# A change to a kernel

A Trainium2 kernel in raw Bass. Each change is traced through the code before it is run; then its result is given, and at the end why.

## The inputs

From the reference program:

~~~python
D_MODEL = 1024
BATCH = 1
SEQ = 512
DEPTH = 2
P_DIM = 256
D_FF = 2816
ML_HEADS = 4
ML_QK_DIM = 64
ML_V_DIM = 128
ML_CHUNK = 64
SW_Q_HEADS = 8
SW_KV_HEADS = 2
SW_HEAD_DIM = 64
WINDOW = 128
REL_BUCKETS = 32
REL_MAX_DIST = 128
EPS = 1e-6
ML_QK_W = ML_HEADS * ML_QK_DIM
ML_V_W = ML_HEADS * ML_V_DIM
SW_Q_W = SW_Q_HEADS * SW_HEAD_DIM
SW_KV_W = SW_KV_HEADS * SW_HEAD_DIM
SPLITS = (ML_QK_W, ML_QK_W, ML_V_W, ML_V_W, ML_HEADS, ML_HEADS, SW_Q_W, SW_KV_W, SW_KV_W, D_MODEL, D_MODEL)
D_IN = 2 * ML_QK_W + 2 * ML_V_W + 2 * ML_HEADS + SW_Q_W + 2 * SW_KV_W + 2 * D_MODEL
CHUNK = 128
D_MIX = D_MODEL
GMLP_HEADS = 4
GMLP_HEAD_DIM = 64
GMLP_W = GMLP_HEADS * GMLP_HEAD_DIM
SSD_HEADS = 6
SSD_HEAD_DIM = 64
SSD_W = SSD_HEADS * SSD_HEAD_DIM
SSD_GROUPS = 2
SSD_STATE = 64
SSD_CONV = 4
SSD_XBC = SSD_W + 2 * SSD_GROUPS * SSD_STATE
MLA_HEADS = 6
MLA_NOPE = 64
MLA_ROPE = 32
MLA_V = 64
MLA_W = MLA_HEADS * MLA_V
MLA_Q_RANK = 384
MLA_KV_RANK = 256
ROPE_BASE = 10000.0
def setup_inputs(seed=0):
    out = dict(first_inputs(seed))
    for name, value in second_inputs(seed + 1).items():
        if name != "x":
            out[name + "_2"] = value
    return out
def setup_inputs(seed=0):
    import zlib
    import numpy as np
    out = dict(_drawn_inputs(seed))
    spreads = {}
    factors = {'b_igate': 64.0,
     'q_norm': 6.9,
     'k_norm': 5.016,
     'sinks': 8.0,
     'ple_norm': 3.348,
     'norm_mix_g_2': 3.145,
     'gmlp_v_norm_g_2': 8.0,
     'gmlp_b_s_2': 8.0,
     'ssd_conv_b_2': 3.773,
     'ssd_norm_g_2': 18.49,
     'mla_q_norm_g_2': 8.0,
     'mla_kv_norm_g_2': 8.0,
     'norm_mlp_g_2': 2.956,
     'final_norm_g_2': 7.833,
     'ssd_d_2': 8.0}
    for name, (base, spread) in spreads.items():
        noise = np.random.default_rng([zlib.crc32(name.encode()), seed]).standard_normal(out[name].shape)
        drawn = base * np.exp(spread * noise) if base else spread * noise
        out[name] = __import__('jax').numpy.asarray(drawn.astype(out[name].dtype))
    for name, factor in factors.items():
        out[name] = (out[name] * factor).astype(out[name].dtype)
    return out
~~~

## The kernel

This version passes the check below. Parts that the changes do not touch are left out, as marked.

~~~python
from contextlib import ExitStack
import concourse.bass as bass
from concourse import mybir
F32 = mybir.dt.float32
F32R = mybir.dt.float32r
BF16 = mybir.dt.bfloat16
ALU = mybir.AluOpType
ACT = mybir.ActivationFunctionType
AX = mybir.AxisListType
P = 128
S = 512
D = 1024
KT = D // P
NT = S // P
# ... lines 15 to 30 left out
SSD_H = 6
# ... lines 32 to 52 left out
C_IDENT, C_ROT, C_KEYS, C_BACKK, C_MQS, C_MSQ, C_TRI, C_BACK = [P * n for n in range(8)]
# ... lines 54 to 56 left out
CONSTS = 8 * P
# ... lines 58 to 62 left out
class Block2:
# ... lines 64 to 68 left out
def at(layer, per_layer, const, i=None, step=0):
    e = const if layer is None else layer * per_layer + const
    return e if i is None else e + i * step
def program(nc, a):
    ctx = ExitStack()
    with ctx:
# ... lines 75 to 86 left out
        small = place("small", [P, 64])
        g_first = small[:, 48:48 + KT]
        d_skip_now = place("d_skip_now", [P, 3])
        dt_now = place("dt_now", [SSD_H, 2])
        b_gate_now = place("b_gate_now", [ML_H, 2])
        pick = place("pick", [P, SSD_H], F32R)
# ... lines 93 to 103 left out
        tmp = [tmp_all[:, n, :] for n in range(4)]
# ... lines 105 to 107 left out
        acc = place("acc", [P, S])
        var = place("var", [P, S])
        const = place("const", [P, CONSTS])
        ones = place("ones", [P, P])
# ... lines 112 to 117 left out
        a_col = place("a_col", [P, NT, SSD_H], offset=union + 1024)
        dt_col = place("dt_col", [P, NT, SSD_H], offset=union + 1024 + 96)
# ... lines 120 to 129 left out
        def at_kb(name, kb, shape, dt=F32):
            return place(name, shape, dt, offset=region + int(kb * 1024))
# ... lines 132 to 152 left out
        gate = [at_kb(f"gate{n}", kb, [P, S])
                for n, kb in enumerate((80, 82, 84, 86, 44, 46, 48, 42, 58, 60, 62, 64, 66))] + tmp[0:3]
# ... lines 155 to 171 left out
        cql = at_kb("cql", 58, [P, 3, S], F32R)
        ckh = at_kb("ckh", 64, [P, 2, S], F32R)
        ckl = at_kb("ckl", 68, [P, 2, S], F32R)
        gv_sq = at_kb("gv_sq", 72, [P, 2, S])
        gv_tok = at_kb("gv_tok", 76, [P, NT, 2 * P])
# ... lines 177 to 182 stand in the diff
        sd_w = [at_kb("sd_w0", 77, [P, 1280]), at_kb("sd_w1", 72, [P, 1280])]
        sd_p = [at_kb("sd_p0", 82, [P, 1280]), place("sd_p1", [P, 1280], offset=bias_at + 2048)]
        y_sq = at_kb("y_sq", 77, [P, 3, S])
        c_sq = at_kb("c_sq", 14, [P, 5, S])
        k_rot = at_kb("k_rot", 26, [P, S])
# ... lines 188 to 194 left out
        ident = const[:, C_IDENT:C_IDENT + P]
        mask_qs = const[:, C_MQS:C_MQS + P]
        mask_sq = const[:, C_MSQ:C_MSQ + P]
        tri_st = const[:, C_TRI:C_TRI + P]
        bank = [ctx.enter_context(nc.psum_tensor(f"bank{n}", [P, S], F32)) for n in range(4)]
        mb = ctx.enter_context(nc.psum_tensor("mb", [P, 4, S], F32))
        B4, B5, B6, B7 = (mb[:, n, :] for n in range(4))
        scratch = nc.dram_tensor("toeplitz_rows", [SW_H, P, TOEP], F32, kind="Internal").ap()
        names = """split_done slab_used hi_ready tile_ready tile_evacuated setup_first setup_const setup_rows setup_rel
            setup_read setup_t setup_copied rel_psum toep_row toep_out toep_in consts_ready
            x_final sq_ready ss_ready ss_psum inv_var rstd_ready xl_ready
            silu_done hidden_ready gate_landed gate_split gates_psum gate_pre log1p ml_rows_done rows_split emt_done
            v_turned v_copied c_turned c_copied bc_ready bc_copied w_ready sc_ready p_ready pv_done abs_done
            head_done num_sq ml_ss ml_inv ml_rs ml_bc ml_bc_read mo_done ha_rounded ha_ready
            qk_squared qk_ss qk_read qk_inv qk_rs qk_bc qk_bc_read kk_copied
            lg_ready lg_read mx_ready ex_ready share_ready pn_ready pt_ready pt_copied o_ready o_done
            sig_done mixed_ready p_landed p_turned pt_split sg_done half_read ple_added kr_landed
            gv_squared gv_ss gv_inv gv_rs gv_normed gv_turned gv_copied ws_landed ws_turned ws_copied
# ... lines 213 to 219 stand in the diff
        x_landed = [sem(f"x_landed{t}") for t in range(NT)]
        q_landed = [sem(f"q_landed{n}") for n in range(RAW_SLOTS)]
        raw_landed = [sem(f"raw_landed{n}") for n in range(RAW_SLOTS)]
        s = type("Sems", (), sm)
        def tiles_out(B, L, t, i=None, step=0):
            return at(L, B.tiles, B.base_tile + t + 1 + TILE_BANKS, i, step)
        def tiles_in(B, L, t, i=None, step=0):
            return at(L, B.tiles, B.base_tile + t + 1, i, step)
        def norm_no(B, L, k):
            return at(L, B.norms, B.base_norm + k + 1)
# ... lines 230 to 233 left out
        def _(sp):
# ... lines 235 to 267 left out
            with sp.Fori(0, 2) as L:
# ... lines 269 to 273 left out
                with nc.allow_non_contiguous_dma("eight columns and parameters of a few bytes"):
# ... lines 275 to 277 left out
                    for c, name in ((0, "b_igate"), (1, "b_fgate")):
                        sp.dma_start(b_gate_now[:, c:c + 1], a[name][bass.ds(L, 1), :].rearrange("l h -> h l"))\
                          .then_inc(s.small_landed, 16)
                sp.dma_start(sinks_now[:], a["sinks"][bass.ds(L, 1), :].to_broadcast([P, SW_H])).then_inc(s.small_landed, 16)
# ... lines 282 to 300 left out
            with sp.Fori(0, 2) as L:
                B = Block2
# ... lines 303 to 305 left out
                for u, tile in enumerate(ORDER2):
                    if u == 4:
# ... lines 308 to 310 left out
                        sp.dma_start(bs_now[:], a["gmlp_b_s_2"][bass.ds(L, 1)].rearrange("l (k h) t -> h (l k) t", h=2))\
                          .then_inc(s.small_landed, 16)
                        with nc.allow_non_contiguous_dma("parameters of a few bytes"):
                            for c, name in ((0, "ssd_dt_bias_2"), (1, "ssd_a_log_2")):
                                sp.dma_start(dt_now[:, c:c + 1], a[name][bass.ds(L, 1), :].rearrange("l h -> h l"))\
                                  .then_inc(s.small_landed, 16)
                            for half in range(2):
                                skip = a["ssd_d_2"][bass.ds(L, 1), :].rearrange("l (i two) -> l two i", two=2)[:, half, :]
                                sp.dma_start(d_skip_now[half * 64:half * 64 + 64], skip.to_broadcast([64, 3]))\
                                  .then_inc(s.small_landed, 16)
                    if u == U_DT:
                        with nc.allow_non_contiguous_dma("six columns"):
                            load(B, L, S2_IN + u, part(KT, P, 0, SSD_H), cols(w_in, L, DT_COL, SSD_H))
# ... lines 324 to 329 left out
                with nc.allow_non_contiguous_dma("sixteen columns"):
# ... lines 331 to 367 left out
        def _(gp):
            gp.memset(ones[:], 1.0).then_inc(s.consts_ready, 1)
# ... lines 370 to 377 left out
            gp.tensor_copy(rel_wide[:], rel[:, :, None].to_broadcast([33, SW_H, TOEP_REP])).then_inc(s.consts_ready, 1)
            total = 2 * (B1_SLABS + B2_SLABS)
            with gp.Fori(0, total // SPLIT_SLOTS) as n:
                for j in range(SPLIT_SLOTS):
                    gp.wait_ge(s.hi_ready, n * SPLIT_SLOTS + j + 1)
                    for half in range(2):
                        part = slice(half * (SLAB // 2), (half + 1) * (SLAB // 2))
                        last = gp.tensor_tensor(wl[j][:, part], raw[j % RAW_SLOTS][:, part], wh[j][:, part].bitcast(F32),
                                                ALU.subtract)
                    last.then_inc(s.split_done, 1)
        @block.tensor
        def _(pe):
# ... lines 390 to 424 left out
            def sum_squares(B, L, k):
                pe.wait_ge(s.ss_ready, half_no(B, L, k, 1))
                pe.matmul(B4, ones[:], acc[:], start=True, stop=True).then_inc(s.ss_psum, 1)
# ... lines 428 to 450 left out
            def turn(out, in_, k=P):
                if k == P:
                    return pe.transpose(out, in_, ident)
                return pe.matmul(out, in_, const[0:k, C_IDENT:C_IDENT + k], start=True, stop=True)
            x_banks = [b[:] for b in bank] + [B4, B5, B6, B7]
            pe.wait_ge(s.setup_first, 2 * 16)
            turn(B7[:, 0:KT], rows1[R_FFN1:R_FFN1 + KT, 0, :], KT).then_inc(s.setup_t, 1)
# ... lines 458 to 469 left out
            turn(B4[:, 2 * R1 + 2 * R2:2 * R1 + 2 * R2 + KT], rows3[:], KT).then_inc(s.setup_t, 1)
# ... lines 471 to 511 left out
            def mlstm(L):
                pe.wait_ge(s.setup_const, 2 * 16)
                pe.wait_ge(s.gate_split, at(L, 1, 2))
                pe.wait_ge(s.inv_var, norm_no(Block1, L, 1))
# ... lines 516 to 539 left out
                def minus_m(pair):
# ... lines 541 to 549 left out
                    else:
                        pe.matmul(B4, sel4[:], var[0:ML_H, :], start=True, stop=True).then_inc(s.bc_ready, 1)
# ... lines 552 to 573 left out
                for pair in range(2):
# ... lines 575 to 583 left out
                    if pair:
                        for j in range(NT):
                            for h in range(ML_H):
                                o = ML_OFF[j]
                                last = pe.matmul(B5[32 * h:32 * h + 32, j * P:S], ones[:, 0:32], ml_p[h][:, o:o + S - j * P],
# ... lines 589 to 593 left out
                for h in range(ML_H):
                    last = pe.matmul(B7[32 * h:32 * h + 32, :], ones[:, 0:32], tmp[h][:], start=True, stop=True)
# ... lines 596 to 616 left out
            def swa(L):
                pe.wait_ge(s.qk_squared, at(L, 1, 1))
                for u, sel in ((0, C_SEL0), (4, C_SELK), (1, C_SEL), (2, C_SEL), (3, C_SEL)):
                    r = 32 * (u % 4)
                    last = pe.matmul(B6[r:r + 32, :], const[:, sel:sel + 32], qk_sq[:, u, :], start=u < 4, stop=u > 0)
# ... lines 622 to 625 left out
                for h in range(ML_H):
                    rows = slice(32 * h, 32 * h + 32)
                    pe.matmul(mb[:, h, :], const[rows, C_IDENT + 32 * h:C_IDENT + 32 * h + 1].to_broadcast([32, P]), acc[rows, :],
                              start=True, stop=True).then_inc(s.ml_bc, 1)
                gate_unit(L, 8)
                def root_broadcast(n):
                    u, r = QK_ORDER[n], 32 * (QK_ORDER[n] % 4)
                    back = C_BACKK if u == 4 else C_BACK
                    pe.matmul(mb[:, QK_BANK[n], :], const[r:r + 32, back:back + P], var[r:r + 32, :], start=True, stop=True)\
# ... lines 635 to 659 left out
                for b in range(8):
# ... lines 661 to 671 left out
                    if b == 0:
                        for t in range(NT):
                            last = turn(B6[:, t * P:(t + 1) * P], proj[:, 17, t * P:(t + 1) * P])
# ... lines 675 to 679 left out
                    for side in sides:
                        for i in range(SW_G):
                            last = turn(mb[:, 2 + side, i * P:(i + 1) * P], lg[:, b % 2, i, side * P:(side + 1) * P])
# ... lines 683 to 766 left out
            def more_in2(L, u):
                unit(Block2, L, S2_IN + u, T2_IN + u, xh, xl)
            def query_unit(L, h):
                unit(Block2, L, S2_QB + h // 2, T2_QB + h, cqh, cql, kts=3, c0=(h % 2) * P, pitch=2 * P,
                     new=h % 2 == 0)
# ... lines 772 to 786 stand in the diff
                for t in range(NT):
                    for k in range(2):
                        o = (t % 2) * 2 * P + k * P
                        last = turn(mb[:, 1 + t // 2, o:o + P], proj2[:, 2 + k, t * P:(t + 1) * P])
                last.then_inc(s.gv_turned, 1)
                for u in range(8, 10):
# ... lines 793 to 801 stand in the diff
                            h = 2 * k + par
                            out = mb[64 * par:64 * par + 64, k, c * P:(c + 1) * P]
                            last = pe.matmul(out, gv_tok[:, c, h * 64:h * 64 + 64], ws_t[:, h, :], start=False,
                                             stop=c == NT - 1)
                last.then_inc(s.gm_psum, 1)
            def ssd(L):
# ... lines 808 to 810 left out
                for t in range(NT):
                    for k in range(3):
                        last = turn(mb[:, t, k * P:(k + 1) * P], conv[:, k, t * P:(t + 1) * P])
                last.then_inc(s.xs_turned, 1)
                more_in2(L, U_C + 1)
# ... lines 816 to 823 stand in the diff
                        pe.wait_ge(s.cb_copied, at(L, 8, 2 * j))
                    c0 = 2 * P if j == 3 else 0
                    for g in range(2):
                        pe.matmul(mb[:, 2 + g, c0:c0 + S - j * P], conv[64 * g:64 * g + 64, 3, j * P:(j + 1) * P],
                                  conv[64 * g:64 * g + 64, 4, j * P:S], start=True, stop=True).then_inc(s.cb_ready, 1)
                def decays(h):
                    if h == 1:
                        pe.wait_ge(s.dcol_copied, at(L, 1, 1))
                    elif h:
                        pe.wait_ge(s.sw_ready, at(L, 24, 4 * (h - 2) + 4))
                    pe.matmul(mb[:, h % 2, :], picked(h), rows_hl[64:96 + SSD_H, :], start=True, stop=True)\
# ... lines 835 to 844 left out
                for i in range(3):
# ... lines 846 to 850 left out
                    elif i == 1:
                        pe.wait_ge(s.c_squared, at(L, 1, 1))
                        for k in range(3):
                            pe.matmul(B7[0:64, :], ones[:, 0:64], c_sq[:, k, :], start=k == 0, stop=k == 2)
                        for k in range(2):
                            last = pe.matmul(B7[64:P, :], ones[:, 0:64], c_sq[:, 3 + k, :], start=k == 0, stop=k == 1)
                        last.then_inc(s.c_ss, 1)
# ... lines 858 to 860 left out
                        pe.wait_ge(s.c_read, at(L, 1, 1))
                    else:
                        more_in2(L, U_Z + 2)
                        pe.wait_ge(s.c_split, at(L, 1, 1))
# ... lines 865 to 876 left out
            def mla(L):
                B = Block2
# ... lines 879 to 881 left out
                for half, k in ((0, 0), (64, 2)):
                    pe.matmul(B7[half:half + 64, :], ones[:, 0:64], y_sq[:, k, :], start=True, stop=False)
                for half in (0, 64):
                    last = pe.matmul(B7[half:half + 64, :], ones[half:half + 64, 0:64], y_sq[half:half + 64, 1, :],
# ... lines 886 to 891 left out
                pe.wait_ge(s.c_rs, at(L, 1, 1))
                pe.wait_ge(s.sw_ready, at(L, 24, 24))
                for t in range(NT):
                    last = pe.matmul(B4[:, t:t + 1], var[64:65, t * P:(t + 1) * P], ones[64:65, 0:1], start=True, stop=True)
                last.then_inc(s.rk_psum, 1)
# ... lines 897 to 915 left out
                pe.wait_ge(s.rot_done, at(L, 2, 2))
# ... lines 917 to 927 left out
                def turned(c):
# ... lines 929 to 932 left out
                    for j in range(n + 1):
                        last = turn(mb[:, c % 2, j * P:(j + 1) * P], prob[:, c % 4, j * P:(j + 1) * P])
# ... lines 935 to 949 left out
                def pair_turned(i):
                    pe.wait_ge(s.ao_scaled, at(L, MLA_H, 2 * i + 2))
                    for t in range(NT):
                        last = turn(mb[:, 3, t * P:(t + 1) * P], o_tok[:, t, i * P:(i + 1) * P])
# ... lines 954 to 986 left out
            for L in range(2):
                B = Block2
# ... lines 989 to 1024 left out
            for t in range(NT):
                for j in range(4):
                    last = turn(mb[:, t, j * P:(j + 1) * P], y_sb[0][:, j, t * P:(t + 1) * P])
                last.then_inc(s.fin_turned, 1)
            pe.wait_ge(s.tile_evacuated, tiles_out(Block2, 1, T2_MLP + 2 * (HALF2 + 8) - 1))
# ... lines 1030 to 1041 left out
        def _(act):
# ... lines 1043 to 1062 left out
            def norm(B, L, k, n):
# ... lines 1064 to 1068 left out
                act.wait_ge(s.inv_var, norm_no(B, L, k))
                act.activation(rstd[:], var[:], ACT.Sqrt).then_inc(s.rstd_ready, 1)
                if n is not None:
                    ahead(B, L, n + 1, 3)
            def ffn(L, k, n, t, silu0):
                norm(Block1, L, k, n)
                def pair(f, i=None):
                    act.wait_ge(s.tile_evacuated, tiles_out(Block1, L, t + 2 * f, i, 4))
                    act.activation(tmp[f % 2][:], tmp[f % 2][:], ACT.Silu).then_inc(s.silu_done, 1)
# ... lines 1078 to 1091 left out
            def mlstm(L):
                act.wait_ge(s.tile_evacuated, tiles_out(Block1, L, T_IN + 11))
                act.activation(proj[:, 8:12, :], proj[:, 8:12, :], ACT.Sigmoid).then_inc(s.mo_done, 1)
                fp, ig, e1, e2 = ml_rows[0:4]
# ... lines 1096 to 1100 left out
                act.activation(e1[:], e2[:], ACT.Ln, bias=1.0).then_inc(s.log1p, 1)
                ahead(Block1, L, S_IN + 12, 3)
                act.wait_ge(s.ml_rows_done, at(L, 1, 1))
                act.activation(var[0:ML_H, :], ml_rows[7][:], ACT.Exp, scale=-1.0).then_inc(s.emt_done, 1)
# ... lines 1105 to 1120 left out
                for pair in range(2):
# ... lines 1122 to 1125 left out
                    for h in range(2 * pair, 2 * pair + 2):
                        act.wait_ge(s.head_done, at(L, ML_H, h + 1))
                        act.activation(tmp[h][:], mb[:, 2 + h % 2, :], ACT.Square).then_inc(s.num_sq, 1)
# ... lines 1129 to 1131 left out
                act.activation(acc[:], B5, ACT.Abs).then_inc(s.abs_done, 1)
                ahead(Block1, L, S_GATE + 5, 1)
            def swa(L):
# ... lines 1135 to 1138 left out
                act.activation(acc[:], acc[:], ACT.Sqrt).then_inc(s.ml_rs, 1)
                act.wait_ge(s.qk_inv, at(L, 1, 1))
                act.activation(var[:], var[:], ACT.Sqrt).then_inc(s.qk_rs, 1)
# ... lines 1142 to 1145 left out
                for b in range(8):
# ... lines 1147 to 1152 left out
                    act.activation(small[:, 16:20], small[:, 8:12], ACT.Exp).then_inc(s.ex_ready, 1)
# ... lines 1154 to 1173 left out
            def ple(L):
# ... lines 1175 to 1181 left out
                act.wait_ge(s.inv_var, norm_no(Block1, L, 3))
                act.activation(rstd[:], var[:], ACT.Sqrt).then_inc(s.rstd_ready, 1)
# ... lines 1184 to 1214 left out
            act.dma_start(const[:, P:CONSTS], a["const_pack"][:, P:CONSTS]).then_inc(s.setup_const, 16)
# ... lines 1216 to 1243 left out
            def gmlp(L):
                for u in range(4):
                    act.wait_ge(s.tile_evacuated, tiles_out(Block2, L, T2_IN + u))
                    act.activation(proj2[:, u, :], proj2[:, u, :], ACT.Gelu_apprx_tanh)
                if L == 0:
                    act.dma_start(rope[:], a["rope_pack"]).then_inc(s.rope_landed, 16)
                act.drain()
                act.activation(gv_sq[:], proj2[:, 2:4, :], ACT.Square).then_inc(s.gv_squared, 1)
                ahead(Block2, L, S2_IN + 4, 2)
                act.wait_ge(s.gv_inv, at(L, 1, 1))
                act.activation(tmp[1][:], tmp[0][:], ACT.Sqrt).then_inc(s.gv_rs, 1)
                ahead(Block2, L, S2_IN + 6, 4)
            def ssd(L):
# ... lines 1257 to 1265 left out
                act.activation(tmp[3][0:SSD_H, :], tmp[1][0:SSD_H, :], ACT.Ln, bias=1.0).then_inc(s.dt_log, 1)
                ahead(Block2, L, S2_IN + U_C + 1, 1)
                def weights(h):
                    act.wait_ge(s.abc_copied, at(L, SSD_H, h + 1))
                    w = sd_w[h == SSD_H - 1]
                    for j in range(NT):
                        if h:
                            act.wait_ge(s.sp_ready, at(L, 24, 4 * h - 3 + j if h < SSD_H - 1 else 4 * 3))
# ... lines 1274 to 1292 left out
                for h in range(SSD_H):
                    if h == 2:
                        act.wait_ge(s.tile_evacuated, tiles_out(Block2, L, T2_IN + U_C + 4))
                        act.activation(c_sq[:], proj2[:, 13:18, :], ACT.Square).then_inc(s.c_squared, 1)
                    if h < SSD_H - 1:
                        weights(h + 1)
                    if h == 4:
                        act.wait_ge(s.c_inv, at(L, 1, 1))
# ... lines 1301 to 1304 left out
                        last.then_inc(s.c_rs, 1)
                    ahead(Block2, L, S2_IN + U_C + 4 + h, 1)
                    if h == 4:
                        act.wait_ge(s.tile_evacuated, tiles_out(Block2, L, T2_IN + U_Z + 2))
                        act.activation(proj2[:, 4:7, :], proj2[:, 4:7, :], ACT.Silu).then_inc(s.z_silu, 1)
            def mla(L):
# ... lines 1311 to 1313 left out
                act.wait_ge(s.rot_done, at(L, 2, 1))
# ... lines 1315 to 1320 left out
                act.activation(y_root[1][:], tmp[0][:], ACT.Sqrt).then_inc(s.y_rs, 1)
                act.wait_ge(s.rk_psum, at(L, 1, 1))
# ... lines 1323 to 1325 left out
                for t in range(NT):
                    n = T2_KVB + 3 + t
                    act.wait_ge(s.tile_ready, tiles_in(Block2, L, n))
                    act.activation(v_tok[:, t, :, 0:64],
                                   bank[(Block2.base_tile + n) % TILE_BANKS][:, 0:6 * 64].rearrange("p (h c) -> p h c", h=MLA_H),
                                   ACT.Copy, scale=small[:, 56 + t:57 + t]).then_inc(s.tile_evacuated, 1)
# ... lines 1332 to 1336 left out
                for c in range(NT * MLA_H):
# ... lines 1338 to 1342 left out
                    act.activation(prob[:, c % 4, 0:w], bank[c % TILE_BANKS][:, 0:w], ACT.Exp,
                                   bias=small[:, 32 + n:33 + n], scale=-1.0).then_inc(s.ae_ready, 1)
# ... lines 1345 to 1374 left out
            for j in range(4, KT):
                act.wait_ge(s.tile_evacuated, tiles_out(Block2, 1, T2_MLP + 2 * (HALF2 + 8) - KT + j))
                act.activation(tmp[j - 4][:], x_sb[:, j, :], ACT.Square).then_inc(s.fin_squared, 1)
                act.activation(y_sb[1][:, j - 4, :], x_sb[:, j, :], ACT.Copy, scale=last_gain(j)).then_inc(s.fin_y, 1)
            act.wait_ge(s.inv_var, norm_no(Last, None, 0))
            act.activation(small[:, 4:8], small[:, 0:4], ACT.Sqrt)
            act.drain().then_inc(s.rstd_ready, 1)
            for t in range(NT):
                act.wait_ge(s.fin_turned, NT + t + 1)
                act.activation(out_tok[:, t, S:2 * S], bank[t][:], ACT.Copy, scale=small[:, 4 + t:5 + t]).then_inc(s.fin_scaled, 1)
        @block.vector
        def _(dve):
# ... lines 1387 to 1427 left out
            def norm(B, L, k, g):
# ... lines 1429 to 1436 left out
                dve.wait_ge(s.ss_psum, norm_no(B, L, k))
                invert(var[:], B4, 1.0 / D).then_inc(s.inv_var, 1)
            def scaled_tile(B, L, k, t, out, i=None, step=0, rows=(0, P), inc=1):
                dve.wait_ge(s.rstd_ready, norm_no(B, L, k))
                return read_tile(B, L, t, out, rstd, i, step, rows, inc)
            def add_x(B, L, t, j, scale=1.0, inc=1):
                dve.wait_ge(s.tile_ready, tiles_in(B, L, t))
                dve.scalar_tensor_tensor(out=x_sb[:, j, :], in0=bank[(B.base_tile + t) % TILE_BANKS][:], scalar=scale,
                                         in1=x_sb[:, j, :], op0=ALU.mult, op1=ALU.add).then_inc(s.tile_evacuated, inc)
# ... lines 1446 to 1454 left out
            dve.tensor_scalar(toep[:], B5[:, 0:TOEP], -1.0, None, ALU.mult).then_inc(s.toep_row, 1)
# ... lines 1456 to 1482 left out
            def mlstm(L):
                fp, ig, e1, e2, fc, cc, mm, mt, lf = ml_rows
# ... lines 1485 to 1493 left out
                dve.tensor_scalar(fp[:], fp[:], b_gate_now[:, 1:2], None, ALU.add).then_inc(s.gate_pre, 1)
# ... lines 1495 to 1511 left out
                dve.tensor_tensor(mt[:], mm[:], fc[:], ALU.add).then_inc(s.ml_rows_done, 1)
# ... lines 1513 to 1517 left out
                dve.tensor_copy(c_col[:].rearrange("p t h -> p (t h)"), B5[:, 0:NT * ML_H]).then_inc(s.c_copied, 1)
                more_in(L, 15)
                def minus_m(h):
                    dve.wait_ge(s.bc_ready, at(L, ML_H + 1, h + 1))
                    row = mb[:, h % 2, :].rearrange("p (t q) -> p t q", t=NT)
                    dve.tensor_tensor(neg_md[h % 2][:].rearrange("p (t q) -> p t q", t=NT), row,
                                      mask_sq[:, None, :].to_broadcast([P, NT, P]), ALU.add).then_inc(s.bc_copied, 1)
# ... lines 1525 to 1557 left out
                dve.tensor_tensor(acc[:], acc[:], B4, ALU.max)
                dve.drain()
                dve.scalar_tensor_tensor(out=acc[:], in0=acc[:], scalar=EPS, in1=acc[:], op0=ALU.mult, op1=ALU.mult)
# ... lines 1561 to 1564 left out
                dve.scalar_tensor_tensor(out=acc[:], in0=B7, scalar=1.0 / P, in1=acc[:], op0=ALU.mult, op1=ALU.add)
                dve.drain()
                dve.reciprocal(acc[:], acc[:]).then_inc(s.ml_inv, 1)
# ... lines 1568 to 1574 left out
            def swa(L):
                dve.wait_ge(s.qk_ss, at(L, 1, 1))
                dve.tensor_scalar(var[:], B6, 1.0 / 64, EPS, ALU.mult, ALU.add).then_inc(s.qk_read, 1)
                dve.drain()
                dve.reciprocal(var[:], var[:]).then_inc(s.qk_inv, 1)
                dve.tensor_scalar(small[:, 0:1], p1[:, L * R1 + R_QN:L * R1 + R_QN + 1], -0.125, None, ALU.mult)
# ... lines 1581 to 1585 left out
                for n, u in enumerate(QK_ORDER):
                    gain = small[:, 0:1] if u < 4 else p1[:, L * R1 + R_KN:L * R1 + R_KN + 1]
# ... lines 1588 to 1595 left out
                dve.tensor_tensor(hal[:], num_sb[:], hah[:].bitcast(F32), ALU.subtract).then_inc(s.ha_ready, 1)
# ... lines 1597 to 1599 left out
                def biased(b):
# ... lines 1601 to 1604 left out
                    for side in range(2):
                        last = dve.tensor_tensor(of_side(lg[:, b % 2], side)[:, :, lo:2 * P],
                                                 mb[:, side, :].rearrange("p (i k) -> p i k", i=2)[:, :, lo:2 * P],
                                                 of_side(bias[:, g * SW_G:(g + 1) * SW_G], side)[:, :, lo:2 * P], ALU.add)
                    last.then_inc(s.lg_read, 1)
                    dve.drain()
                    dve.tensor_reduce(small[:, 20:24], buf, AX.X, ALU.min)
                    dve.drain()
                    sinks = sinks_now[:, g * SW_G:g * SW_G + SW_G]
                    dve.scalar_tensor_tensor(out=small[:, 4:8], in0=sinks, scalar=-1.0, in1=small[:, 20:24], op0=ALU.mult,
                                             op1=ALU.min)
                    dve.drain()
                    dve.tensor_tensor(small[:, 8:12], sinks, small[:, 4:8], ALU.add).then_inc(s.mx_ready, 1)
                def share(b):
                    dve.wait_ge(s.ex_ready, at(L, 8, b + 1))
                    dve.tensor_tensor(small[:, 24:28], small[:, 12:16], small[:, 16:20], ALU.add)
                    dve.drain()
                    dve.reciprocal(small[:, 28:32], small[:, 24:28]).then_inc(s.share_ready, 1)
# ... lines 1623 to 1646 left out
            def gated(L):
                for j in range(4, KT):
                    a_tile(L, j)
                for j in range(KT):
# ... lines 1651 to 1654 left out
                    dve.tensor_tensor(ga[:], ga[:], gb[:], ALU.add)
# ... lines 1656 to 1661 left out
            def ple(L):
# ... lines 1663 to 1665 left out
                def gated_embedding(j):
# ... lines 1667 to 1670 left out
                    last = dve.tensor_tensor(x_sb[:, j, :], x_sb[:, j, :], ple, ALU.add)
# ... lines 1672 to 1689 left out
            for L in range(2):
                ffn(L, 0, p1[:, R1 + R_FFN1:R1 + R_FFN1 + KT] if L else g_first, p1[:, L * R1 + R_MIX:L * R1 + R_MIX + KT], T_FFN1, 0)
                norm(Block1, L, 1, p1[:, L * R1 + R_MIX:L * R1 + R_MIX + KT])
                dve.wait_ge(s.small_landed, at(L, 3 * 16, 3 * 16))
# ... lines 1694 to 1703 left out
            def more_in2(L, u):
                tile = ORDER2[u]
                scaled_tile(Block2, L, 0, T2_IN + u, proj2[:, tile, :])
            def convolve(L, k):
# ... lines 1708 to 1710 left out
                dve.tensor_scalar(part, proj2[:, 7 + k, :], w(3), p2[:, L * R2 + Q_CB + k:L * R2 + Q_CB + k + 1], ALU.mult,
                                  ALU.add)
                for tap in range(3):
# ... lines 1714 to 1717 left out
                    out = part if tap < 2 else conv[:, k, :]
                    last = dve.scalar_tensor_tensor(out=out[:, lag:S], in0=proj2[:, 7 + k, 0:S - lag], scalar=w(tap),
                                                    in1=part[:, lag:S], op0=ALU.mult, op1=ALU.add)
                return last
            def gmlp(L):
# ... lines 1723 to 1728 stand in the diff
                dve.wait_ge(s.ws_turned, at(L, 1, 1))
                dve.tensor_tensor(ws_t[:], B7.rearrange("p (h t) -> p h t", h=4),
                                  tri_st[:, None, :].to_broadcast([P, 4, P]), ALU.mult).then_inc(s.ws_copied, 1)
                more_in2(L, 6)
                dve.wait_ge(s.gv_rs, at(L, 1, 1))
                for k in range(2):
                    last = dve.scalar_tensor_tensor(out=proj2[:, 2 + k, :], in0=proj2[:, 2 + k, :],
                                                    scalar=p2[:, L * R2 + Q_GV + k:L * R2 + Q_GV + k + 1], in1=tmp[1][:], op0=ALU.mult,
                                                    op1=ALU.mult)
                last.then_inc(s.gv_normed, 1)
                convolve(L, 1)
                more_in2(L, 7)
                dve.wait_ge(s.gv_turned, at(L, 1, 1))
# ... lines 1742 to 1754 stand in the diff
                for k in range(2):
                    last = dve.tensor_tensor(proj2[:, k, :], mb[:, k, :], proj2[:, k, :], ALU.mult)
                last.then_inc(s.gm_done, 1)
            def query_scale(L):
                dve.wait_ge(s.c_rs, at(L, 1, 1))
                dve.scalar_tensor_tensor(out=acc[:], in0=tmp[3][:], scalar=-MLA_SCALE, in1=rope[:], op0=ALU.mult, op1=ALU.mult)
                dve.drain()
            def query(L, h):
                read_tile(Block2, L, T2_QB + h, q_all[h][:], acc)
            def ssd(L):
                if L == 0:
                    dve.wait_ge(s.setup_const, 2 * 16)
# ... lines 1767 to 1772 stand in the diff
                for t in range(NT):
# ... lines 1774 to 1783 stand in the diff
                dve.drain()
# ... lines 1785 to 1792 stand in the diff
                    dve.tensor_tensor(tmp[h % 2][:].rearrange("p (t q) -> p t q", t=NT),
                                      mb[:, h % 2, :].rearrange("p (t q) -> p t q", t=NT),
                                      mask_sq[:, None, :].to_broadcast([P, NT, P]), ALU.add).then_inc(s.abc_copied, 1)
                def latent(k):
# ... lines 1797 to 1801 left out
                    return dve.scalar_tensor_tensor(out=lo, in0=proj2[:, 13 + k, :], scalar=g, in1=hi.bitcast(F32),
                                                    op0=ALU.mult, op1=ALU.subtract)
# ... lines 1804 to 1811 left out
                def y_add(i):
                    dve.wait_ge(s.y_psum, at(L, 3, i + 1))
                    dve.scalar_tensor_tensor(out=conv[:, i, :], in0=conv[:, i, :], scalar=d_skip_now[:, i:i + 1],
                                             in1=mb[:, 2 + i % 2, :], op0=ALU.mult, op1=ALU.add).then_inc(s.y_added, 1)
                for i in range(3):
                    for side in range(2):
                        h = 2 * i + side
                        for j in range(NT):
# ... lines 1820 to 1823 left out
                            dve.scalar_tensor_tensor(out=sd_p[side][:, o:o + w], in0=cb[h // 3][j], scalar=dt_col[:, j, h:h + 1],
                                                     in1=sd_w[h == SSD_H - 1][:, o:o + w], op0=ALU.mult, op1=ALU.mult).then_inc(s.sp_ready, 1)
                    if i == 0:
# ... lines 1827 to 1829 left out
                        latent(4).then_inc(s.c_split, 1)
                        more_in2(L, U_Z)
                    elif i == 1:
                        dve.wait_ge(s.c_ss, at(L, 1, 1))
                        dve.tensor_scalar(tmp[2][0:64, :], B7[0:64, :], 1.0 / 384, EPS, ALU.mult, ALU.add)
                        dve.tensor_scalar(tmp[2][64:P, :], B7[64:P, :], 1.0 / 256, EPS, ALU.mult, ALU.add).then_inc(s.c_read, 1)
                        dve.drain()
                        dve.reciprocal(tmp[2][:], tmp[2][:]).then_inc(s.c_inv, 1)
# ... lines 1838 to 1851 left out
            def key_rotary(L):
                rows, again = slice(64, MLA_D), slice(MLA_D, P)
                dve.wait_ge(s.rope_landed, 16)
# ... lines 1855 to 1857 left out
                dve.tensor_tensor(k_rot[again, :], k_rot[rows, :], swapped[rows, :], ALU.add)
                dve.drain()
                dve.tensor_tensor(k_rot[rows, :], k_rot[rows, :], swapped[rows, :], ALU.add).then_inc(s.rot_done, 1)
            def mla(L):
                B = Block2
# ... lines 1863 to 1865 left out
                dve.tensor_scalar(tmp[0][:], B7, 1.0 / 192, EPS, ALU.mult, ALU.add)
                dve.drain()
                dve.reciprocal(tmp[0][:], tmp[0][:]).then_inc(s.y_inv, 1)
                for h in range(4, MLA_H):
                    query(L, h)
                for i in range(3):
# ... lines 1872 to 1874 left out
                    dve.tensor_tensor(k_all[0:64, 2 * i, :], src[0:64, :], var[0:64, :], ALU.mult)
                    dve.tensor_tensor(k_all[0:64, 2 * i + 1, :], src[64:P, :], var[64:P, :], ALU.mult)\
                       .then_inc(s.tile_evacuated, 1)
                dve.drain().then_inc(s.rot_done, 1)
                def biggest(c):
                    n = c % NT
                    dve.wait_ge(s.al_ready, at(L, 24, c + 1))
                    dve.tensor_reduce(small[:, 32 + n:33 + n], bank[c % TILE_BANKS][:, 0:(n + 1) * P], AX.X, ALU.min)\
                       .then_inc(s.am_ready, 1)
                def scan_scaled():
                    dve.wait_ge(s.y_rs, at(L, 1, 1))
                    for k, scale in enumerate(y_root):
                        last = dve.scalar_tensor_tensor(out=tmp[1 + k][:], in0=conv[:, k, :], in1=scale[:], op0=ALU.mult,
                                                        scalar=p2[:, L * R2 + Q_SSD + k:L * R2 + Q_SSD + k + 1], op1=ALU.mult)
                    last.then_inc(s.y_scaled, 1)
                def scan_split():
                    dve.wait_ge(s.y_rounded, at(L, 1, 1))
                    dve.tensor_tensor(xl[:, 2:5, :], tmp_all[:, 1:4, :], xh[:, 2:5, :].bitcast(F32), ALU.subtract)\
                       .then_inc(s.ssd_done, 1)
                def head_scaled(h):
                    dve.wait_ge(s.ao_ready, at(L, MLA_H, h + 1))
                    head = mb[:, 2 + h % 2, 0:NT * 65].rearrange("p (t c) -> p t c", t=NT)
                    share = small[:, 36 + 4 * (h % 2):40 + 4 * (h % 2)]
                    dve.reciprocal(share, head[:, :, 64])
                    dve.drain()
                    dve.tensor_tensor(o_tok[:, :, h * 64:h * 64 + 64], head[:, :, 0:64],
                                      share[:, :, None].to_broadcast([P, NT, 64]), ALU.mult).then_inc(s.ao_scaled, 1)
# ... lines 1902 to 1923 left out
            for L in range(2):
                B = Block2
# ... lines 1926 to 1937 left out
                for half in range(2):
                    t0 = T2_MLP + half * (HALF2 + 8)
                    with dve.Fori(0, HALF2 // 4) as i:
                        for f in range(4):
                            ta, tb = tmp[f % 2], tmp[2 + f % 2]
# ... lines 1943 to 1952 left out
            def more_squares(j):
                dve.wait_ge(s.fin_squared, j - 3)
                last = dve.tensor_tensor(acc[:], acc[:], tmp[j - 4][:], ALU.add)
# ... lines 1956 to 1964 left out
            dve.wait_ge(s.ss_psum, norm_no(Last, None, 0))
            invert(small[:, 0:4], mb[:, 0, 0:4], 1.0 / D).then_inc(s.inv_var, 1)
            dve.wait_ge(s.rstd_ready, norm_no(Last, None, 0))
            for t in range(NT):
                dve.wait_ge(s.fin_turned, t + 1)
                src = mb[:, t, :] if t else out_tok[:, t, 0:S]
                dve.tensor_scalar(out_tok[:, t, 0:S], src, small[:, 4 + t:5 + t], None, ALU.mult).then_inc(s.fin_copied, 1)
# ... lines 1972 to 1975 left out
def constants(np):
# ... lines 1977 to 1979 left out
    for half in range(2):
# ... lines 1981 to 1983 left out
        pack[half::32, C_BACK + 64 * half:C_BACK + 64 * half + 64] = 1.0
# ... lines 1985 to 1988 left out
    for h in range(SSD_H):
# ... lines 1990 to 2023 left out
~~~

## The check

Each version is built for the chip and then run in the instruction-level simulator with its race detector on. The run must end, and the outputs must be finite and agree with the reference within bounds. A version can fail by a data race, a semaphore race, a deadlock, NaN or inf, wrong values, a read of memory that it has not written, or a refusal by the build. The simulator fills memory that was never written with NaN and refuses most reads of bytes that still belong to an earlier tile. The race detector takes semaphore waits and drains, with what follows from them, as order. Queue order serves between TensorE's matmuls and transposes, except in the row-tile case below; on another engine it does not order a compute instruction's write after an earlier compute instruction's read, whatever the distance. It also counts as data races, when nothing orders them, two engines on one PSUM bank and 32-partition quadrant, reads included; two matmuls from different row tiles of one tiling mode into one bank and quadrant; and two Pool instructions in which different Q7 cores both read or both write the same 16 partitions, the cores being counted from each operand's start partition. A wait on an engine's compute instruction covers its earlier compute instructions. Most reads of SBUF or PSUM bytes last written under another tensor's name are refused, padding included.

## Change 1, to the kernel above

~~~diff
--- before.py
+++ after.py
@@ -177,6 +177,8 @@
         ws_t = at_kb("ws_t", 80, [P, 4, P])
         ws_raw = at_kb("ws_raw", 82, [P, 4, P])
         bs_now = at_kb("bs_now", 84, [2, 2, P])
+        back_r = at_kb("back_r", 85, [64, P], F32R)
+        bs_hl = at_kb("bs_hl", 85.5, [64, 2, P], F32R)
         cb_g0 = at_kb("cb0", 72, [P, 1280])
         cb_g1 = [at_kb(f"cb1_{j}", kb, [P, S - j * P]) for j, kb in enumerate((4, 6, 87, 7.5))]
         cb = [[cb_g0[:, ML_OFF[j]:ML_OFF[j] + S - j * P] for j in range(NT)], [c[:] for c in cb_g1]]
@@ -213,7 +215,7 @@
             gm_psum gm_done conv_done conv_silu z_silu xs_turned xs_copied
             dt_pre dt_log dt_rows_done dcol_turned dcol_copied cb_ready cb_copied abc_ready abc_copied sw_ready
             sp_ready y_psum y_added y_done y_squared y_ss y_inv y_rs y_scaled y_rounded ssd_done
-            c_squared c_ss c_read c_inv c_rs c_split rope_landed small_landed rk_psum rot_done
+            c_squared c_ss c_read c_inv c_rs c_split rope_landed small_landed gv_added bs_split rk_psum rot_done
             key_rows al_ready am_ready ae_ready at_ready at_copied ao_ready ao_scaled ot_ready ao_done
             fin_squared fin_y fin_turned fin_copied fin_scaled stored""".split()
         sm = {n: sem(n) for n in names}
@@ -772,15 +774,13 @@
             def gmlp(L):
                 for u in range(4, 6):
                     more_in2(L, u)
-                pe.wait_ge(s.gv_squared, at(L, 1, 1))
-                pe.wait_ge(s.inv_var, norm_no(Block2, L, 0))
-                for k in range(2):
-                    last = pe.matmul(B4, ones[:], gv_sq[:, k, :], start=k == 0, stop=k == 1)
-                last.then_inc(s.gv_ss, 1)
                 pe.wait_ge(s.ws_landed, at(L, 16, 16))
                 for h in range(4):
                     last = turn(B7[:, h * P:(h + 1) * P], ws_raw[:, h, :])
                 last.then_inc(s.ws_turned, 1)
+                pe.wait_ge(s.gv_added, at(L, 1, 1))
+                pe.wait_ge(s.inv_var, norm_no(Block2, L, 0))
+                pe.matmul(B4, ones[:], gv_sq[:, 0, :], start=True, stop=True).then_inc(s.gv_ss, 1)
                 for u in range(6, 8):
                     more_in2(L, u)
                 pe.wait_ge(s.gv_normed, at(L, 1, 1))
@@ -793,9 +793,9 @@
                     more_in2(L, u)
                 pe.wait_ge(s.gv_copied, at(L, 1, 1))
                 pe.wait_ge(s.ws_copied, at(L, 1, 1))
-                pe.wait_ge(s.small_landed, at(L, 5 * 16, 2 * 3 * 16 + 5 * 16))
+                pe.wait_ge(s.bs_split, at(L, 1, 1))
                 for k in range(2):
-                    pe.matmul(mb[:, k, :], const[0:2, C_BACK:C_BACK + P], bs_now[:, k, None, :].to_broadcast([2, NT, P]),
+                    pe.matmul(mb[:, k, :], back_r[0:34, :], bs_hl[0:34, k, None, :].to_broadcast([34, NT, P]),
                               start=True, stop=False)
                     for c in range(NT):
                         for par in range(2):
@@ -816,8 +816,7 @@
                 pe.wait_ge(s.dt_rows_done, at(L, 1, 1))
                 pe.wait_ge(s.xs_copied, at(L, 1, 1))
                 for t in range(NT):
-                    turn(B5[:, t * SSD_H:(t + 1) * SSD_H], acc[0:SSD_H, t * P:(t + 1) * P], SSD_H)
-                    last = turn(B5[:, 64 + t * SSD_H:64 + (t + 1) * SSD_H], var[0:SSD_H, t * P:(t + 1) * P], SSD_H)
+                    last = turn(B5[:, t * (32 + SSD_H):(t + 1) * (32 + SSD_H)], acc[0:32 + SSD_H, t * P:(t + 1) * P], 32 + SSD_H)
                 last.then_inc(s.dcol_turned, 1)
                 def products(j):
                     if j in (1, 2):
@@ -1723,6 +1722,8 @@
                 for u in range(5):
                     more_in2(L, u)
                 convolve(L, 0)
+                dve.wait_ge(s.gv_squared, at(L, 1, 1))
+                dve.tensor_tensor(gv_sq[:, 0, :], gv_sq[:, 0, :], gv_sq[:, 1, :], ALU.add).then_inc(s.gv_added, 1)
                 more_in2(L, 5)
                 dve.wait_ge(s.gv_ss, at(L, 1, 1))
                 invert(tmp[0][:], B4, 1.0 / (2 * P)).then_inc(s.gv_inv, 1)
@@ -1742,13 +1743,20 @@
                 for q in range(2):
                     last = dve.tensor_copy(gv_tok[:, 2 * q:2 * q + 2, :].rearrange("p t c -> p (t c)"), mb[:, 1 + q, :])
                 last.then_inc(s.gv_copied, 1)
+                dve.wait_ge(s.small_landed, at(L, 5 * 16, 2 * 3 * 16 + 5 * 16))
+                dve.memset(bs_hl[:].bitcast(F32), 0.0)
+                dve.tensor_copy(back_r[:], const[0:64, C_BACK:C_BACK + P])
+                dve.drain()
+                dve.tensor_copy(bs_hl[0:2, :, :], bs_now[:])
+                dve.drain()
+                dve.tensor_tensor(bs_hl[32:34, :, :], bs_now[:], bs_hl[0:2, :, :].bitcast(F32), ALU.subtract)\
+                   .then_inc(s.bs_split, 1)
                 convolve(L, 2)
                 convolve(L, 3)
                 more_in2(L, 8)
                 convolve(L, 4).then_inc(s.conv_done, 1)
                 more_in2(L, U_DT)
                 dve.drain()
-                dve.wait_ge(s.small_landed, at(L, 5 * 16, 2 * 3 * 16 + 5 * 16))
                 dve.tensor_scalar(tmp[2][0:SSD_H, :], proj2[0:SSD_H, 12, :], dt_now[:, 0:1], None, ALU.add)\
                    .then_inc(s.dt_pre, 1)
                 dve.wait_ge(s.gm_psum, at(L, 1, 1))
@@ -1767,6 +1775,8 @@
                     dve.tensor_copy(mask16[:, 0, :], ident)
                     dve.tensor_scalar(mask16[:, 1, :], mask_qs, -1.0, None, ALU.mult)
                 pre, e1 = tmp[2][0:SSD_H, :], tmp[3][0:SSD_H, :]
+                dt_rows = acc[32:32 + SSD_H, :]
+                dve.memset(acc[0:64, :], 0.0)
                 dve.memset(rows_hl[64:P, :].bitcast(F32), 0.0)
                 more_in2(L, U_C)
                 dve.wait_ge(s.xs_turned, at(L, 1, 1))
@@ -1774,10 +1784,10 @@
                     last = dve.tensor_copy(xs_tok[:, t, :], mb[:, t, 0:384])
                 last.then_inc(s.xs_copied, 1)
                 dve.wait_ge(s.dt_log, at(L, 1, 1))
-                dve.scalar_tensor_tensor(out=var[0:SSD_H, :], in0=pre, scalar=0.0, in1=e1, op0=ALU.max, op1=ALU.add)
+                dve.scalar_tensor_tensor(out=dt_rows, in0=pre, scalar=0.0, in1=e1, op0=ALU.max, op1=ALU.add)
                 dve.tensor_scalar(small[0:SSD_H, 2:3], small[0:SSD_H, 1:2], -1.0, None, ALU.mult)
                 dve.drain()
-                dve.tensor_scalar(tmp[0][0:SSD_H, :], var[0:SSD_H, :], small[0:SSD_H, 2:3], None, ALU.mult)
+                dve.tensor_scalar(tmp[0][0:SSD_H, :], dt_rows, small[0:SSD_H, 2:3], None, ALU.mult)
                 dve.drain()
                 dve.tensor_tensor_scan(acc[0:SSD_H, :], ones[0:SSD_H, 0:1].to_broadcast([SSD_H, S]), tmp[0][0:SSD_H, :], 0.0,
                                        ALU.mult, ALU.add).then_inc(s.dt_rows_done, 1)
@@ -1785,8 +1795,9 @@
                 split_rows(acc[0:SSD_H, :], SSD_H, 1.0)
                 more_in2(L, U_C + 1)
                 dve.wait_ge(s.dcol_turned, at(L, 1, 1))
-                dve.tensor_scalar(a_col[:].rearrange("p t h -> p (t h)"), B5[:, 0:NT * SSD_H], -1.0, None, ALU.mult)
-                dve.tensor_copy(dt_col[:].rearrange("p t h -> p (t h)"), B5[:, 64:64 + NT * SSD_H]).then_inc(s.dcol_copied, 1)
+                columns = B5[:, 0:NT * (32 + SSD_H)].rearrange("p (t h) -> p t h", t=NT)
+                dve.tensor_scalar(a_col[:], columns[:, :, 0:SSD_H], -1.0, None, ALU.mult)
+                dve.tensor_copy(dt_col[:], columns[:, :, 32:32 + SSD_H]).then_inc(s.dcol_copied, 1)
                 dve.drain()
                 def decays(h):
                     dve.wait_ge(s.abc_ready, at(L, SSD_H, h + 1))
~~~

### Trace

1. Hunks in order.
 - Tensors: `back_r` [64,128] F32R at 85 KB; `bs_hl` [64,2,128] F32R at 85.5 KB.
 - Semaphores `gv_added`, `bs_split`.
 - PE gmlp: weight turns (B7) now precede the norm sum; the sum (B4) is one matmul of `gv_sq[:, 0, :]` after `gv_added`; the `gv_squared` wait is gone.
 - PE bias matmul: K=34 F32R into `mb[:, k, :]`, waits `bs_split`.
 - PE dcol: one K=38 turn per t into B5.
 - DVE gmlp: plane add; build of `back_r`/`bs_hl`; `small_landed` wait moved earlier.
 - DVE ssd: `memset(acc[0:64, :])`; `dt_rows` = `acc[32:38]` replaces `var[0:6]`; B5 read with pitch 38.

2. Space. `back_r` takes 512 bytes, 85 to 85.5 KB; `bs_hl` takes 1024 bytes, 85.5 to 86.5. `bs_now` is 84 to 85, `ws_raw` 82 to 84, `cb1_2` 87 to 88: disjoint. `sd_p0` covers 82 to 87 (5120 bytes), but its first write is in ssd, after DVE's `dve.wait_ge(s.gm_psum, at(L, 1, 1))`, and that semaphore rises after the PE reads of `back_r` and `bs_hl`. Nothing live through ssd can sit there, since `sd_p0` already overwrote it. Lines 132 to 171 are partly left out, so a tensor live only in gmlp cannot be excluded.

3. Does B7 lose an order now that the turns precede `inv_var`? The wait that moved behind them is `inv_var`; the `gv_squared` wait is gone, and the `gv_added` wait now stands behind them. PE has already issued units 4 and 5. With four tile banks, unit 4 reuses unit 0's bank, so it needs unit 0's evacuation; that instruction is `scaled_tile`, behind `dve.wait_ge(s.rstd_ready, ...)`, itself after ACT's `inv_var` wait. DVE's and ACT's older B7 reads are therefore behind PE before the first turn. The helper `unit` is not printed, but bank reuse requires that wait.

4. Plane add. ACT writes both planes, then raises `gv_squared`; DVE waits for it, adds in place at equal addresses, raises `gv_added`; PE waits for 1, then 2. One matmul with start and stop gives the same sum. B4's older DVE reader is covered by the retained `inv_var` wait. The reader `invert(tmp[0][:], B4, ...)` still waits `gv_ss`. The values are right.

5. Cycle? DVE stops at `gv_squared` after tiles 0 to 4. ACT's Square needs only the evacuations of 0 to 3. But tile 4 needs its slab, which ACT prepares by `ahead(B, L, n + 1, 3)` in `norm`, before Square: no dependence back on `gv_added`. PE reaches `gv_added` after unit 5 and `ws_landed`. Unit 5 needs tile 1 evacuated, long done. ACT's gmlp holds no weight load, and the issue of that DMA is left out; PE already needed it before unit 6. The chain runs forward.

6. The `small_landed` wait, 80 at L=0. SP issues the DMAs at `u == 4`. DVE waits after `gv_turned`, with tiles 0 to 7 taken, so SP has passed u = 4. For L=1 the value is 256, unchanged. `dt_now` remains covered because DVE waited earlier in its own stream. PE's lost wait comes back through `bs_split`. The next layer's overwrite of `bs_now` follows `gm_psum`-class progress, which now includes DVE's reads through `bs_split`.

7. Bias build. `memset` and the `back_r` copy touch different bytes; a drain; `bs_hl[0:2]` from `bs_now`, both [2,2,128]; a drain; the low part into `bs_hl[32:34]`. Inputs both start at partition 0, so the two-input start rule holds. Rows 2 to 31 stay zero. `pack[half::32, C_BACK + 64 * half ...] = 1.0` puts ones in rows 0, 32 for columns 0 to 63 and rows 1, 33 for columns 64 to 127. Product: hi + lo of each head, as before. K=34 reads only rows 0 to 33, all written under their own names. `const` reached DVE earlier: PE's mlstm waited `setup_const` before `bc_ready`, which DVE awaited. The zeroed F32 bitcast is the form used for `rows_hl`.

8. PSUM group. The first matmul, start=True, covers all 128 partitions and 512 columns; the later start=False ones add. The Trainium skill's PSUM page says a `first_mm` clears the bank over the quadrants written, which is one opener per bank here. The opener's row extent now needs 64 rows rather than 32; the followers use 128. They are not two row tiles of one mode.

9. dcol. For t = 0, 1, 3 the outputs are columns 0 to 37, 38 to 75, 114 to 151, inside one bank. Column c of a block is acc row c: 0 to 5 the scan, 32 to 37 dt. The identity slice is 38×38, and with rows 6 to 31 zeroed there is no NaN times 0. DVE reads `columns[:, :, 0:6]` and `[:, :, 32:38]`; the [P,4,6] shapes match `a_col` and `dt_col`.

10. Is `tensor_scalar(tmp[0][0:6], dt_rows, small[0:6, 2:3])` legal, tensor at partition 32 and pointer scalar at 0? The Trainium skill's Vector page names the instructions refused for differing start partitions, and `tensor_scalar` is not among them; its hold model treats such a pair as runnable. Only one SBUF tensor input exists, so the two-input hang clause does not apply.

11. Order on acc. Is `memset(acc[0:64, :])` ordered before the `dt_rows` write? No drain lies between; there are the `rows_hl` memset, one tile read and four copies of 384 columns. The skill's Vector page says one intervening DVE op removed stale reads after a write; it states nothing on two writes. The check's explicit no-distance rule concerns a write after a read, and this pair is two writes. This is the thinnest spot. The scan's write of rows 0 to 5 is behind two drains. Earlier DVE reads of acc are behind gmlp's drains, and PE's norm read behind `ss_psum`. PE reads acc after `dt_rows_done`, which covers the `dt_rows` write too. No later consumer of `var[0:6]` as dt is printed; the printed ones were the removed turn and the `tensor_scalar` into `tmp[0]`, which now reads `dt_rows`.

12. Weighing. No certain fault was met. The riskiest new access is the undrained second write to `acc[32:38]`; several full-width instructions separate it from the memset, and the wait on `dt_log` adds no order. A smaller risk is unseen data at 85 to 86.5 KB. The forecast is that the version passes, with a data race as the likeliest alternative.

Verdict before the run: it passes the check (chance of passing: 70 in 100).

### Result

The version failed with a data race.

~~~text
RaceCondition: Single-core race (core 0)
WRITE(acc_73) without proper synchronization with prior op WRITE(acc_73) which is DVE instruction #1257, but this WRITE is only synchronized with DVE instructions through #1254.
Prior Instruction I-17916 : DVE Memset out=[dt.float32@acc_73_set:[[512, 64], [1, 512]]] mode=Const constant=0 
Current Instruction I-17927 : DVE TensorScalarPtr wait:S[dt_log]>=1 out=[dt.float32@acc_73_set+16384:[[512, 6], [1, 512]]] in=[dt.float32@tmp_all_70_set+1024:[[2048, 6], [1, 512]], 0, dt.float32@tmp_all_70_set+1536:[[2048, 6], [1, 512]]] op0=AluOpType.max reverse0=False op1=AluOpType.add reverse1=False apply_transpose=False is_tensor_scalar_addr=False is_scalar_tensor_tensor=True is_tensor_tensor_scan=False negate_second_output=False 
~~~

## Trying a fix

Step 11 already found this fault. Instruction #1257 (I-17916) is `dve.memset(acc[0:64, :], 0.0)`. I-17927 is the `dt_rows` write, at byte 16384, row 32 of `acc`. It is ordered only through #1254, so a drain has to part them.

~~~diff
--- before.py
+++ after.py
@@ -1785,4 +1785,5 @@
                 last.then_inc(s.xs_copied, 1)
                 dve.wait_ge(s.dt_log, at(L, 1, 1))
+                dve.drain()
                 dve.scalar_tensor_tensor(out=dt_rows, in0=pre, scalar=0.0, in1=e1, op0=ALU.max, op1=ALU.add)
                 dve.tensor_scalar(small[0:SSD_H, 2:3], small[0:SSD_H, 1:2], -1.0, None, ALU.mult)
~~~

The drain completes the memset before the write of rows 32 to 37. The scan's write of rows 0 to 5 already had two drains in front, and the `bs_hl` writes have their own. No semaphore count or byte of space changes, and the drain waits for DVE's own work only, so no cycle arises. What remains is a fault hidden behind this stop: the 38-row turn, the left-out users of `var`, or the second layer. A pass is likely. Chance of passing: 86 in 100.

The patched version passed the check.

The run confirms that a drain before the `dt_rows` write closes the race, and that no further fault shows; the patched version was not run on a chip. The patch cures the fault and keeps the whole change. The try's "at byte 16384, row 32" has the wrong unit: the offset counts elements, 32 rows of 512.

## Why change 1 failed

The check's statement that waits and drains are order decides the case: off TensorE, two overlapping writes need one of them in between. Before the change no printed line of `ssd` cleared `acc`, dt went to `var[0:SSD_H, :]`, and the scan's write came after two drains.

On the chip, by the hold model of the Trainium skill's Vector page, an instruction whose SBUF output starts in another quadrant than the last one's is held until all earlier Vector instructions finish. The `rows_hl[64:P]` memset directly follows the one at partition 0, so by that model the first has finished before it starts.

The trace in hindsight. Step 11 reached the right pair and failed to conclude. It said "No drain lies between", and step 12 said that "the wait on `dt_log` adds no order"; under the check's statement that is already the failure. Step 12 then let "several full-width instructions" stand in for order, and step 11 leaned on the explicit clause about a write after a read, as if two writes might be exempt. The skill's sentence on one intervening DVE op is a measurement of stale reads, not a rule of the detector. Step 11's "it states nothing on two writes" is false as well: the hold model on that page goes by where the last output started, and so bears on two writes. Listing the instructions from the memset to `out=dt_rows`, with the DVE position that each wait reaches, would have shown the gap.

Step 6 also has a wrong number: `at(L, 5 * 16, 2 * 3 * 16 + 5 * 16)` gives 96 + 80 = 176 at L=0, not 80; 256 at L=1 is right. Its conclusion stands.

To carry over. When a change makes two instructions of one non-TensorE engine write the same bytes, as a clearing memset and a later row write do here, find the drain or the wait between them that covers the first write. Under this detector, intervening instructions do not order the two writes.
